# A change to a kernel

A Trainium2 kernel in Tile. Each change is traced through the code before it is run; then its result is given, and at the end why.

## The inputs

From the reference program:

~~~python
D_MODEL = 2048
BATCH = 1
SEQ = 256
DEPTH = 1
BLOCK = 128
N_BRANCH = 4
BRANCH_W = D_MODEL // 4
A_HEADS = 4
A_HD = BRANCH_W // (2 * A_HEADS)
B_WIDTH = BRANCH_W
B_BLOCKS = 8
B_CONV = 4
B_C = 8.0
C_HEADS = 4
C_HD = BRANCH_W // C_HEADS
D_HEADS = 8
D_KV = 2
D_GROUP = D_HEADS // D_KV
D_HD = BRANCH_W // D_HEADS
WINDOW = 128
D_FF = -(-8 * D_MODEL // (3 * 256)) * 256
IN_SIZES = (
    2 * A_HEADS * A_HD, 2 * A_HEADS * A_HD, 2 * A_HEADS * A_HD,
    B_WIDTH, B_WIDTH,
    C_HEADS * C_HD, C_HEADS * C_HD, C_HEADS * C_HD, C_HEADS,
    D_HEADS * D_HD, D_KV * D_HD, D_KV * D_HD,
    N_BRANCH * D_MODEL,
)
IN_COLS = sum(IN_SIZES)
RMS_EPS = 1e-6
NEG_INF = -1e30
kernel_name = 'hybrid_gated_diff_rglru_fox_swa_block'
_drawn_inputs = setup_inputs
def setup_inputs(seed: int = 0) -> dict:
    key = jax.random.key(seed)
    ks = jax.random.split(key, 26)
    f32 = jnp.float32
    def nrm(k, shape, scale):
        return jax.random.normal(k, shape, f32) * scale
    bw = B_WIDTH // B_BLOCKS
    a8 = jax.random.uniform(ks[15], (DEPTH, B_WIDTH), f32, 0.9, 0.999)
    a0 = a8 ** (1.0 / B_C)
    return {
        'x': nrm(ks[0], (BATCH, SEQ, D_MODEL), 1.0),
        'norm_mix': 1.0 + nrm(ks[1], (DEPTH, D_MODEL), 0.02),
        'w_in': nrm(ks[2], (DEPTH, D_MODEL, IN_COLS), D_MODEL ** -0.5),
        'b_gate': nrm(ks[3], (DEPTH, N_BRANCH * D_MODEL), 0.02),
        'diff_lq1': nrm(ks[4], (DEPTH, A_HD), 0.1),
        'diff_lk1': nrm(ks[5], (DEPTH, A_HD), 0.1),
        'diff_lq2': nrm(ks[6], (DEPTH, A_HD), 0.1),
        'diff_lk2': nrm(ks[7], (DEPTH, A_HD), 0.1),
        'diff_subln': 1.0 + nrm(ks[8], (DEPTH, 2 * A_HD), 0.02),
        'lru_conv_w': nrm(ks[9], (DEPTH, B_CONV, B_WIDTH), B_CONV ** -0.5),
        'lru_conv_b': nrm(ks[10], (DEPTH, B_WIDTH), 0.02),
        'lru_wa': nrm(ks[11], (DEPTH, B_BLOCKS, bw, bw), bw ** -0.5),
        'lru_ba': nrm(ks[12], (DEPTH, B_WIDTH), 0.02),
        'lru_wx': nrm(ks[13], (DEPTH, B_BLOCKS, bw, bw), bw ** -0.5),
        'lru_bx': nrm(ks[14], (DEPTH, B_WIDTH), 0.02),
        'lru_lambda': jnp.log(a0) - jnp.log1p(-a0),
        'fox_b_f': 2.0 + nrm(ks[16], (DEPTH, C_HEADS), 0.5),
        'swa_sinks': nrm(ks[17], (DEPTH, D_HEADS), 0.5),
        'w_branch': nrm(ks[18], (DEPTH, N_BRANCH, BRANCH_W, D_MODEL), BRANCH_W ** -0.5),
        'w_out': nrm(ks[19], (DEPTH, D_MODEL, D_MODEL), D_MODEL ** -0.5),
        'norm_ffn': 1.0 + nrm(ks[20], (DEPTH, D_MODEL), 0.02),
        'w_ffn_gate': nrm(ks[21], (DEPTH, D_MODEL, D_FF), D_MODEL ** -0.5),
        'w_ffn_up': nrm(ks[22], (DEPTH, D_MODEL, D_FF), D_MODEL ** -0.5),
        'w_ffn_down': nrm(ks[23], (DEPTH, D_FF, D_MODEL), D_FF ** -0.5),
        'norm_final': 1.0 + nrm(ks[24], (D_MODEL,), 0.02),
    }
def setup_inputs(seed=0):
    import zlib
    import numpy as np
    out = dict(_drawn_inputs(seed))
    spreads = {}
    factors = {'norm_mix': 2.989,
     'b_gate': 8.0,
     'diff_lk1': 4.223,
     'diff_lq2': 4.431,
     'diff_subln': 19.555,
     'lru_ba': 22.145,
     'lru_bx': 46.198,
     'swa_sinks': 44.648,
     'norm_ffn': 4.325,
     'norm_final': 22.847,
     'lru_conv_b': 4.82}
    for name, (base, spread) in spreads.items():
        noise = np.random.default_rng([zlib.crc32(name.encode()), seed]).standard_normal(out[name].shape)
        drawn = base * np.exp(spread * noise) if base else spread * noise
        out[name] = jnp.asarray(drawn.astype(out[name].dtype))
    for name, factor in factors.items():
        out[name] = (out[name] * factor).astype(out[name].dtype)
    return out
~~~

## The kernel

This version passes the check below. Parts that the changes do not touch are left out, as marked.

~~~python
from contextlib import ExitStack
import concourse.bass as bass
import concourse.tile as tile
from concourse import mybir
from concourse.masks import make_identity
from concourse._compat import with_exitstack
F32 = mybir.dt.float32
F32R = mybir.dt.float32r
AF = mybir.ActivationFunctionType
ALU = mybir.AluOpType
AX = mybir.AxisListType
P = 128
S = 256
D = 2048
NKT = D // P
DFF = 5632
NFT = DFF // P
NEG = -1.0e30
EPS = 1.0e-6
LAM_INIT = 0.2
C_AQ, C_AK, C_AV, C_BX, C_BG, C_CQ, C_CK, C_CV, C_CF, C_GZ = (
    0, 512, 1024, 1536, 2048, 2560, 3072, 3584, 4096, 4868)
W_CF = 772
@with_exitstack
def hybrid_block_kernel(
    ctx: ExitStack,
    tc: tile.TileContext,
    x, norm_mix, w_in, b_gate, diff_lq1, diff_lk1, diff_lq2, diff_lk2, diff_subln,
# ... lines 29 to 31 left out
):
# ... lines 33 to 37 left out
    w_out = w_out[0]
    w_fg = w_ffn_gate[0]
    w_fu = w_ffn_up[0]
    w_fd = w_ffn_down[0]
    const = ctx.enter_context(tc.tile_pool(name="const", bufs=1))
    small = ctx.enter_context(tc.tile_pool(name="small", bufs=2))
    wp = ctx.enter_context(tc.tile_pool(name="wp", bufs=4))
    uv = ctx.enter_context(tc.tile_pool(name="uv", bufs=1))
    psa = ctx.enter_context(tc.tile_pool(name="psa", bufs=2, space=bass.MemoryType.PSUM))
    psb = ctx.enter_context(tc.tile_pool(name="psb", bufs=4, space=bass.MemoryType.PSUM))
    def act(o, i, f=AF.Copy, **kw):
        return nc.scalar.activation(o, i, f, **kw)
    def tt(o, a, b, op, eng=None):
        return (eng or nc.vector).tensor_tensor(out=o, in0=a, in1=b, op=op)
    def ts(o, a, s1, s2, op0, op1=None):
        if op1 is None:
            return nc.vector.tensor_scalar(out=o, in0=a, scalar1=s1, scalar2=None, op0=op0)
        return nc.vector.tensor_scalar(out=o, in0=a, scalar1=s1, scalar2=s2, op0=op0, op1=op1)
    def stt(o, a, s, b, op0, op1, **kw):
        return nc.vector.scalar_tensor_tensor(out=o, in0=a, scalar=s, in1=b, op0=op0, op1=op1, **kw)
    def bank():
        return psb.tile([P, 512], F32, tag="ps", name="ps")
    def rd(t):
        return t.bitcast(F32)
    ident = const.tile([P, P], F32, name="ident")
    pg = const.tile([NKT, P], F32, name="pg")
    nc.scalar.dma_start(pg, norm_mix[0].rearrange("(k p) -> k p", p=P))
    make_identity(nc, ident)
    mhalf = const.tile([P, 8], F32, name="mhalf")
    nc.vector.memset(mhalf, -0.5)
    warm = const.tile([P, 8], F32, name="warm")
    act(warm, mhalf, AF.Square)
    def rsqrt(o, ms, n, scale=None):
        t = ms if scale is None else small.tile([P, n], F32, tag=f"rq_t{n}", name="rq_t")
        y = small.tile([P, n], F32, tag=f"rq_y{n}", name="rq_y")
        z = small.tile([P, n], F32, tag=f"rq_z{n}", name="rq_z")
        if scale is not None:
            ts(t, ms, scale, EPS, ALU.mult, ALU.add)
        tt(y, t, mhalf[:, :n], ALU.pow, nc.gpsimd)
        tt(z, y, y, ALU.mult)
        tt(z, z, t, ALU.mult)
        ts(z, z, -0.5, 1.5, ALU.mult, ALU.add)
        tt(o, y, z, ALU.mult)
    def log1p_series(o, e, n):
        t = small.tile([P, n], F32, tag=f"lp_t{n}", name="lp_t")
        z2 = small.tile([P, n], F32, tag=f"lp_z{n}", name="lp_z2")
        acc = small.tile([P, n], F32, tag=f"lp_a{n}", name="lp_a")
        ts(t, e, 2.0, None, ALU.add)
        nc.vector.reciprocal(t, t)
        tt(t, t, e, ALU.mult)
        tt(z2, t, t, ALU.mult)
        ts(acc, z2, 2.0 / 17.0, 2.0 / 15.0, ALU.mult, ALU.add)
        for k in (13, 11, 9, 7, 5, 3, 1):
            tt(acc, acc, z2, ALU.mult)
            ts(acc, acc, 2.0 / k, None, ALU.add)
        tt(o, acc, t, ALU.mult)
    def wpiece(src, nk, n, pin=False):
        raw = wp.tile([P, nk, n], F32, tag="raw", name="raw", bufs=5)
        nc.sync.dma_start(raw, src.rearrange("(k p) n -> p k n", p=P))
        hi = wp.tile([P, nk, n], F32R, tag="whi", name="whi")
        lo = wp.tile([P, nk, n], F32R, tag="wlo", name="wlo")
        ins = (act(hi, raw), tt(lo, raw, rd(hi), ALU.subtract))
        if pin:
            for i in ins:
                tc.keep_in_program_order(i)
        return hi, lo
    def mm3(acc, xh, xl, kt, t, wh, wl, first, last, pin=False):
        a = xh[:, kt, t * P:(t + 1) * P]
        b = xl[:, kt, t * P:(t + 1) * P]
        for x_, w_, st, sp_ in ((a, wh, first, False), (a, wl, False, False), (b, wh, False, last)):
            m = nc.tensor.matmul(acc, x_, w_, start=st, stop=sp_)
            if pin:
                tc.keep_in_program_order(m)
    later = []
    parity = [0]
    def chunk(w, xh, xl, nkt, at=4, tail=0):
        parity[0] ^= 1
        accs = [psa.tile([P, 512], F32, tag=f"acc{parity[0]}", name="acc") for _ in range(2)]
        rest = []
        for k0 in range(0, nkt, 2):
            if k0 == at:
                while later:
                    later.pop(0)()
            hi, lo = wpiece(w[k0 * P:(k0 + 2) * P, :], 2, 512)
            for j in range(2):
                kt = k0 + j
                for t in range(2):
                    if t and kt >= nkt - tail:
                        rest.append((kt, hi[:, j, :], lo[:, j, :]))
                        continue
                    mm3(accs[t], xh, xl, kt, t, hi[:, j, :], lo[:, j, :], kt == 0, kt == nkt - 1,
                        pin=kt >= nkt - tail)
        for kt, h, lo in rest:
            mm3(accs[1], xh, xl, kt, 1, h, lo, kt == 0, kt == nkt - 1, pin=True)
        return accs
    def trans_bank(nat, c0, nblk):
        pt = bank()
        for i in range(nblk):
            for t in range(2):
                nc.tensor.transpose(pt[:, i * S + t * P:i * S + (t + 1) * P],
                                    nat[:, t, (c0 + i) * P:(c0 + i + 1) * P], ident)
        return pt
    def to_T(nat, th, tl, kt0, nblk=4, c0=0, gcol=None, pin=False):
        for i in range(0, nblk, 2):
            pt = trans_bank(nat, c0 + i, 2)
            if gcol is None:
                h = th[:, kt0 + i:kt0 + i + 2, :].rearrange("p a b -> p (a b)")
                lo = tl[:, kt0 + i:kt0 + i + 2, :].rearrange("p a b -> p (a b)")
                act(h, pt)
                tt(lo, pt, rd(h), ALU.subtract)
            else:
                for j in range(2):
                    g = gcol(i + j)
                    ins = (act(th[:, kt0 + i + j, :], pt[:, j * S:(j + 1) * S], scale=g),
                           stt(tl[:, kt0 + i + j, :], pt[:, j * S:(j + 1) * S], g,
                               rd(th[:, kt0 + i + j, :]), ALU.mult, ALU.subtract))
                    if pin:
                        for m in ins:
                            tc.keep_in_program_order(m)
    y12 = ExitStack()
    yp = y12.enter_context(tc.tile_pool(name="yp", bufs=1))
    gx = ExitStack()
    gp = gx.enter_context(tc.tile_pool(name="gp", bufs=2, side="right"))
    att = ExitStack()
    ap_ = att.enter_context(tc.tile_pool(name="attn", bufs=1, side="right"))
    uth = uv.tile([P, NKT, S], F32R, tag="th", name="uth")
    utl = uv.tile([P, NKT, S], F32R, tag="tl", name="utl")
    zb = const.tile([P, 512], mybir.dt.bfloat16, name="zb")
    nc.vector.memset(zb, 0.0)
    warm_ps = bank()
    def pe_warm(n):
        for _ in range(n):
            tc.keep_in_program_order(nc.tensor.matmul(warm_ps, zb[:, :P], zb, start=True, stop=True))
    pe_warm(6)
    ptg = bank()
    nc.tensor.transpose(ptg[:, :NKT], pg, ident[:NKT, :NKT])
    gmix = const.tile([P, NKT], F32, name="gmix")
    nc.vector.tensor_copy(gmix, ptg[:, :NKT])
    ss = small.tile([P, 2, 4], F32, name="ss")
    xq_tiles = []
    accd = [psa.tile([P, 512], F32, tag=f"acc{1 - i // 2}", name="acc") for i in range(4)]
    n1 = W_CF - 512
    def x_load(kt):
        if kt % 4 == 0:
            xq_tiles.append(gp.tile([P, 2, 512], F32, tag="gate" if kt % 8 else "mixed", name="xq"))
        c0 = kt % 4 * P
        nc.sync.dma_start(xq_tiles[-1][:, :, c0:c0 + S],
                          x[:, kt * P:(kt + 2) * P].rearrange("(t p) n -> p t n", p=P))
    def x_trans(kt):
        pt = trans_bank(xq_tiles[kt // 4], kt % 4, 1)[:, :S]
        g = gmix[:, kt:kt + 1]
        tc.keep_in_program_order(act(uth[:, kt, :], pt, scale=g))
        tc.keep_in_program_order(stt(utl[:, kt, :], pt, g, rd(uth[:, kt, :]), ALU.mult, ALU.subtract))
    x_load(0)
    x_trans(0)
    pe_warm(3)
    for kt in range(NKT):
        hi, lo = wpiece(w_in[kt * P:(kt + 1) * P, C_CF:C_CF + W_CF], 1, W_CF, pin=True)
        if kt == 1:
            x_load(2)
        elif kt % 2 == 0 and 2 <= kt < NKT - 2:
            x_load(kt + 2)
        if kt < NKT - 1:
            x_trans(kt + 1)
        for t in range(2):
            mm3(accd[t][:, :n1], uth, utl, kt, t, hi[:, 0, :n1], lo[:, 0, :n1], kt == 0, kt == NKT - 1)
        for t in range(2):
            mm3(accd[2 + t], uth, utl, kt, t, hi[:, 0, n1:], lo[:, 0, n1:], kt == 0, kt == NKT - 1)
        if kt % 4 in (1, 2):
            junk = ap_.tile([P, 512], F32, tag="junk", name="junk")
            q, t = kt // 4, kt % 4 - 1
            tc.keep_in_program_order(act(junk, xq_tiles[q][:, t, :], AF.Square, accum_out=ss[:, t, q:q + 1]))
    pr = ap_.tile([P, P], F32, name="pr")
    nc.gpsimd.memset(pr, 0.0)
# ... lines 212 to 218 left out
    ptp = bank()
    nc.tensor.transpose(ptp[:, :P], pr, ident)
    prm = const.tile([P, 64], F32, name="prm")
    nc.vector.tensor_copy(prm, ptp[:, :64])
    gffn = prm[:, 0:16]
    gsub = small.tile([P, 1], F32, name="gsub", bufs=1)
    ts(gsub, prm[:, 48:49], 1.0 - LAM_INIT, None, ALU.mult)
    wab = ap_.tile([P, 4, P], F32, name="wab")
    wxb = ap_.tile([P, 4, P], F32, name="wxb")
# ... lines 228 to 232 left out
    sinks = ap_.tile([P, 8], F32, name="sinks")
    nc.gpsimd.dma_start(sinks, swa_sinks[0].partition_broadcast(P))
    foxb = ap_.tile([P, 4], F32, name="foxb")
    nc.gpsimd.dma_start(foxb, fox_b_f[0].partition_broadcast(P))
    dl = ap_.tile([P, 4, 64], F32, name="dl")
    for i, v in enumerate((diff_lq1, diff_lq2, diff_lk1, diff_lk2)):
        nc.gpsimd.dma_start(dl[:, i, :], v[0].partition_broadcast(P))
    nba = ap_.tile([P, S], F32, name="nba")
    nc.gpsimd.iota(nba, pattern=[[1, S]], base=-P, channel_multiplier=-1,
                   allow_small_or_imprecise_dtypes=True)
    nc.gpsimd.affine_select(out=nba, in_=nba, pattern=[[-1, S]], compare_op=ALU.is_ge,
                            fill=NEG, base=P, channel_multiplier=1)
    nbd = ap_.tile([P, S], F32, name="nbd")
    nc.gpsimd.affine_select(out=nbd, in_=nba, pattern=[[1, S]], compare_op=ALU.is_ge,
                            fill=NEG, base=-1, channel_multiplier=-1)
    cmask = ap_.tile([P, S], F32, name="cmask")
# ... lines 249 to 251 left out
    tri = ap_.tile([P, S], F32, name="tri")
# ... lines 253 to 255 left out
    hmask = ap_.tile([P, 2], F32, name="hmask")
# ... lines 257 to 261 left out
    ms = small.tile([P, 2], F32, name="ms", bufs=1)
    nc.vector.tensor_reduce(out=ms, in_=ss, axis=AX.X, op=ALU.add)
    rstd = const.tile([P, 2], F32, name="rstd")
    rsqrt(rstd, ms, 2, 1.0 / D)
    rstd8 = const.tile([P, 2], F32, name="rstd8")
    ts(rstd8, rstd, 0.125, None, ALU.mult)
    rstdc = const.tile([P, 2], F32, name="rstdc")
    ts(rstdc, rstd, float(P) ** -0.5, None, ALU.mult)
    def evac_nat(accs, r, tag="nat"):
        t4 = ap_.tile([P, 2, 512], F32, tag=tag, name="nat4", bufs=3 if tag == "nat" else None)
        act(t4[:, 0, :], accs[0], scale=r[:, 0:1])
        ts(t4[:, 1, :], accs[1], r[:, 1:2], None, ALU.mult)
        return t4
    def t4tile(name):
        return ap_.tile([P, 4, S], F32, tag="t4", name=name, bufs=6)
    def qT_of(nat, name):
        qT = t4tile(name)
        for i in (0, 2):
            pt = trans_bank(nat, i, 2)
            act(qT[:, i:i + 2, :].rearrange("p a b -> p (a b)"), pt)
        return qT
    def y_out(yn, n, gcol=None):
        yh = yp.tile([P, 4, S], F32R, tag=f"yh{n}", name="yh")
        yl = yp.tile([P, 4, S], F32R, tag=f"yl{n}", name="yl")
        to_T(yn, yh, yl, 0, gcol=gcol)
        return yh, yl
    def softmax_T(pw, nkt):
        pt = bank()
        for i in range(2):
            for kt in range(nkt):
                nc.tensor.transpose(pt[:, (i * nkt + kt) * P:(i * nkt + kt + 1) * P],
                                    pw[:, i, kt * P:(kt + 1) * P], ident)
        wT = ap_.tile([P, 2, 2 * P], F32, tag="wT", name="wT", bufs=2)
        act(wT[:, :, :nkt * P], pt[:, :2 * nkt * P].rearrange("p (a b) -> p a b", a=2))
        return wT
    cfx = ap_.tile([P, 2, 4], F32, name="cfx")
    dqn = ap_.tile([P, 2, 512], F32, tag="nat", name="dqn", bufs=3)
    dkd = ap_.tile([P, 2, 2, 2, 64], F32, name="dkd")
    dvn = ap_.tile([P, 2, P], F32, name="dvn")
# ... lines 301 to 308 left out
    def branch_D():
        qT = qT_of(dqn, "dqT")
        kp = t4tile("dkp").rearrange("p (g h) s -> p g h s", g=2)
# ... lines 312 to 318 left out
        nsink = ap_.tile([P, 8], F32, name="nsink")
        tc.keep_in_program_order(ts(nsink, sinks, -1.0, None, ALU.mult))
        yn = ap_.tile([P, 2, 512], F32, tag="nat", name="ynD", bufs=3)
        for qb in range(2):
# ... lines 323 to 326 left out
            den = small.tile([P, 8], F32, tag="den", name="den")
            for j in range(4):
# ... lines 329 to 332 left out
                L = ap_.tile([P, 2, S], F32, tag="L", name="L", bufs=4)[:, :, :nk]
# ... lines 334 to 336 left out
                nm = small.tile([P, 2], F32, tag="nm", name="nm")
                nc.vector.tensor_reduce(out=nm, in_=L, axis=AX.X, op=ALU.max, negate=True)
                tt(nm, nm, nsink[:, 2 * j:2 * j + 2], ALU.min)
                sd = small.tile([P, 2], F32, tag="sd", name="sd")
                tt(sd, sinks[:, 2 * j:2 * j + 2], nm, ALU.add)
                act(sd, sd, AF.Exp)
                sm = small.tile([P, 2], F32, tag="sm", name="sm")
# ... lines 344 to 358 left out
    bxn = evac_nat(acc_bx, rstd)
    def to_ch(nat, dst):
        for i in (0, 2):
            pt = trans_bank(nat, i, 2)
            act(dst[:, i:i + 2], pt.rearrange("p (a b) -> p a b", a=2))
    xbp = ap_.tile([P, 4, S + 3], F32, name="xbp")
# ... lines 365 to 372 left out
    sp = small.tile([P, 4], F32, name="sp", bufs=1)
    nl = small.tile([P, 4], F32, name="nl", bufs=1)
# ... lines 375 to 380 left out
    nsp8 = small.tile([P, 4], F32, name="nsp8", bufs=1)
# ... lines 382 to 414 left out
    yBh = yp.tile([P, 4, S], F32R, tag="yh1", name="yh")
    yBl = yp.tile([P, 4, S], F32R, tag="yl1", name="yl")
    act(f4(yBh), f4(gb))
    tt(f4(yBl), f4(gb), rd(f4(yBh)), ALU.subtract)
    nlf = small.tile([P, 8], F32, name="nlf", bufs=1)
    cx = cfx.rearrange("p a b -> p (a b)")
    cneg = small.tile([P, 8], F32, name="cneg", bufs=1)
# ... lines 422 to 432 left out
    ncq = small.tile([P, 8], F32, name="ncq", bufs=1)
    nc.vector.tensor_copy(ncq, pcq[:, 0:8])
    acc = chunk(w_in[:, C_CQ:C_CQ + 512], uth, utl, NKT)
    cqT = qT_of(evac_nat(acc, rstdc), "cqT")
    acc = chunk(w_in[:, C_CK:C_CK + 512], uth, utl, NKT)
    ckT = qT_of(evac_nat(acc, rstd), "ckT")
    acc = chunk(w_in[:, C_CV:C_CV + 512], uth, utl, NKT)
    cvn = evac_nat(acc, rstd)
    def branch_C():
        yn = ap_.tile([P, 2, 512], F32, tag="nat", name="ynC", bufs=3)
        for qb in range(2):
# ... lines 444 to 447 left out
            sm = small.tile([P, 4], F32, tag="smc", name="smc")
            for j in range(2):
                L = ap_.tile([P, 2, S], F32, tag="L", name="L", bufs=4)[:, :, :nk]
                pl = bank()
                for hf in range(2):
                    h = 2 * j + hf
                    o = pl[:, hf * S:hf * S + nk]
                    nc.tensor.matmul(o, cqT[:, h, qb * P:(qb + 1) * P], ckT[:, h, 0:nk],
                                     start=True, stop=False)
                    nc.tensor.matmul(o, nlb[:, h, :], tri[:, 0:nk], start=False, stop=(qb == 0))
                    if qb:
                        nc.tensor.matmul(pl[:, hf * S + P:(hf + 1) * S], nlb[:, 4 + h, :], tri[:, 0:P],
                                         start=False, stop=True)
                    stt(L[:, hf, :], o, ncq[:, 4 * qb + h:4 * qb + h + 1], bias, ALU.subtract, ALU.add)
                nm = small.tile([P, 2], F32, tag="nm", name="nm")
                nc.vector.tensor_reduce(out=nm, in_=L, axis=AX.X, op=ALU.max, negate=True)
                for hf in range(2):
                    act(L[:, hf, :], L[:, hf, :], AF.Exp, bias=nm[:, hf:hf + 1],
                        accum_out=sm[:, 2 * j + hf:2 * j + hf + 1])
                wT = softmax_T(L, nkt)
                for hf in range(2):
                    h = 2 * j + hf
                    for kt in range(nkt):
                        nc.tensor.matmul(py[:, h * P:(h + 1) * P], wT[:, hf, kt * P:(kt + 1) * P],
                                         cvn[:, kt, h * P:(h + 1) * P], start=(kt == 0), stop=(kt == nkt - 1))
            nc.vector.reciprocal(sm, sm)
            tt(yn[:, qb, :].rearrange("p (h d) -> p h d", h=4), py.rearrange("p (h d) -> p h d", h=4),
               sm.unsqueeze(2).to_broadcast([P, 4, P]), ALU.mult)
        return y_out(yn, 2)
    yC = branch_C()
    lamt = small.tile([P, 4], F32, name="lamt", bufs=1)
    tt(dl[:, 0:2, :], dl[:, 0:2, :], dl[:, 2:4, :], ALU.mult)
    nc.vector.tensor_reduce(out=lamt[:, 0:2], in_=dl[:, 0:2, :], axis=AX.X, op=ALU.add)
    act(lamt[:, 0:2], lamt[:, 0:2], AF.Exp)
    tt(lamt[:, 2:3], lamt[:, 1:2], lamt[:, 0:1], ALU.subtract)
    ts(lamt[:, 2:3], lamt[:, 2:3], LAM_INIT, None, ALU.subtract)
    acc = chunk(w_in[:, C_AQ:C_AQ + 512], uth, utl, NKT)
    aqT = qT_of(evac_nat(acc, rstd8), "aqT")
    acc = chunk(w_in[:, C_AK:C_AK + 512], uth, utl, NKT)
    akn = evac_nat(acc, rstd)
    akp = [t4tile("akp").rearrange("p (a b) c -> p a b c", a=2) for _ in range(2)]
    for i in (0, 2):
        pt = trans_bank(akn, i, 2)
        pv = pt.rearrange("p (a b) -> p a b", a=2)
        act(akp[i // 2][:, :, 0, :], pv, scale=hmask[:, 0:1])
        ts(akp[i // 2][:, :, 1, :], pv, hmask[:, 1:2], None, ALU.mult)
    acc = chunk(w_in[:, C_AV:C_AV + 512], uth, utl, NKT)
    avn = evac_nat(acc, rstd)
    def branch_A():
        yn = ap_.tile([P, 2, 512], F32, tag="nat", name="ynA", bufs=3)
        for qb in range(2):
            nk = (qb + 1) * P
            nkt = qb + 1
            bias = nba if qb else nba[:, P:S]
            py = bank()
            sm = small.tile([P, 4, 2], F32, tag="sma", name="sma")
            rc = small.tile([P, 4], F32, tag="rca", name="rca")
            for j in range(2):
                W = ap_.tile([P, 2, S], F32, tag="L", name="W", bufs=4)[:, :, :nk]
                for hf in range(2):
                    h = 2 * j + hf
                    pl = bank()
                    nc.tensor.matmul(pl[:, :2 * nk], aqT[:, h, qb * P:(qb + 1) * P], akp[j][:, hf, :, 0:nk],
                                     start=True, stop=True)
                    L = ap_.tile([P, 2, S], F32, tag="L", name="L", bufs=4)[:, :, :nk]
                    stt(L, bias.unsqueeze(1).to_broadcast([P, 2, nk]), 2.0 ** -(2 * (h + 1)),
                        pl[:, :2 * nk].rearrange("p (a b) -> p a b", a=2), ALU.mult, ALU.add)
                    nm = small.tile([P, 2], F32, tag="nm", name="nm")
                    nc.vector.tensor_reduce(out=nm, in_=L, axis=AX.X, op=ALU.max, negate=True)
                    for m in range(2):
                        act(L[:, m, :], L[:, m, :], AF.Exp, bias=nm[:, m:m + 1], accum_out=sm[:, h, m:m + 1])
                    nc.vector.reciprocal(rc[:, h:h + 1], sm[:, h, 1:2])
                    stt(rc[:, h:h + 1], sm[:, h, 0:1], lamt[:, 2:3], rc[:, h:h + 1], ALU.mult, ALU.mult)
                    stt(W[:, hf, :], L[:, 1, :], rc[:, h:h + 1], L[:, 0, :], ALU.mult, ALU.add)
                wT = softmax_T(W, nkt)
                for hf in range(2):
                    h = 2 * j + hf
                    for kt in range(nkt):
                        nc.tensor.matmul(py[:, h * P:(h + 1) * P], wT[:, hf, kt * P:(kt + 1) * P],
                                         avn[:, kt, h * P:(h + 1) * P], start=(kt == 0), stop=(kt == nkt - 1))
            r0 = small.tile([P, 4], F32, tag="r0a", name="r0a")
            nc.vector.reciprocal(r0, sm[:, :, 0])
            y4 = yn[:, qb, :].rearrange("p (h d) -> p h d", h=4)
            tt(y4, py.rearrange("p (h d) -> p h d", h=4), r0.unsqueeze(2).to_broadcast([P, 4, P]), ALU.mult)
            sq = ap_.tile([P, 512], F32, tag="junk", name="sqa")
            tt(sq, yn[:, qb, :], yn[:, qb, :], ALU.mult, nc.gpsimd)
            m4 = small.tile([P, 4], F32, tag="m4", name="m4")
            nc.vector.tensor_reduce(out=m4, in_=sq.rearrange("p (h d) -> p h d", h=4), axis=AX.X, op=ALU.add)
            rsqrt(r0, m4, 4, 1.0 / P)
            tt(y4, y4, r0.unsqueeze(2).to_broadcast([P, 4, P]), ALU.mult)
        return y_out(yn, 0, gcol=lambda i: gsub)
    yA = branch_A()
    att.close()
    mx = ExitStack()
    mxp = mx.enter_context(tc.tile_pool(name="mxp", bufs=1, side="right"))
    mth = mxp.tile([P, NKT, S], F32R, name="mth")
    mtl = mxp.tile([P, NKT, S], F32R, name="mtl")
# ... lines 545 to 548 left out
    for c, n in units:
        if n == 1:
            mixed_of[c] = gp.tile([P, 2, 512], F32, tag="mixed", name="mixed")
        mixed = mixed_of[c]
        col = n * D + c * 512
        bb = gp.tile([P, 512], F32, tag="bb", name="bb")
        nc.gpsimd.dma_start(bb, b_gate[0, col:col + 512].partition_broadcast(P))
        ag = chunk(w_in[:, C_GZ + col:C_GZ + col + 512], uth, utl, NKT)
        gate = gp.tile([P, 2, 512], F32, tag="gate", name="gate")
        for t in range(2):
            stt(gate[:, t, :], ag[t], rstd[:, t:t + 1], bb, ALU.mult, ALU.add)
        act(gate, gate, AF.Sigmoid)
        pp = chunk(w_branch[n, :, c * 512:(c + 1) * 512], ys[n][0], ys[n][1], 4)
        for t in range(2):
            if n == 1:
                tt(mixed[:, t, :], gate[:, t, :], pp[t], ALU.mult)
            else:
                tt(gate[:, t, :], gate[:, t, :], pp[t], ALU.mult)
                tt(mixed[:, t, :], mixed[:, t, :], gate[:, t, :], ALU.add, nc.gpsimd)
        if n == 0:
            later.append(lambda m=mixed, c=c: to_T(m, mth, mtl, 4 * c))
    y12.close()
    hp = ctx.enter_context(tc.tile_pool(name="hp", bufs=1))
    hn = hp.tile([P, 2, D], F32, name="hn")
    fp = ctx.enter_context(tc.tile_pool(name="fp", bufs=2))
    vth = uv.tile([P, NKT, S], F32R, tag="th", name="vth")
    vtl = uv.tile([P, NKT, S], F32R, tag="tl", name="vtl")
    ss2 = small.tile([P, 2, 4], F32, name="ss2", bufs=1)
    def sumsq(dst, src):
        junk = fp.tile([P, 512], F32, tag="junk", name="junk2", bufs=1)
        act(junk, src, AF.Square, accum_out=dst)
    for c in range(4):
        cs = slice(c * 512, (c + 1) * 512)
        nc.sync.dma_start(hn[:, :, cs], x[:, cs].rearrange("(t p) n -> p t n", p=P))
        acc = chunk(w_out[:, cs], mth, mtl, NKT)
        for t in range(2):
            tt(hn[:, t, cs], hn[:, t, cs], acc[t], ALU.add)
        later.append(lambda c=c, cs=cs: to_T(hn[:, :, cs], vth, vtl, 4 * c,
                                             gcol=lambda i: gffn[:, 4 * c + i:4 * c + i + 1]))
        for t in range(2):
            sumsq(ss2[:, t, c:c + 1], hn[:, t, cs])
    mx.close()
    gx.close()
    rstd2 = const.tile([P, 2], F32, name="rstd2")
    ms2 = small.tile([P, 2], F32, name="ms2", bufs=1)
    nc.vector.tensor_reduce(out=ms2, in_=ss2, axis=AX.X, op=ALU.add)
    rsqrt(rstd2, ms2, 2, 1.0 / D)
    hid = ctx.enter_context(tc.tile_pool(name="hid", bufs=1))
    hth = hid.tile([P, NFT, S], F32R, name="hth")
    htl = hid.tile([P, NFT, S], F32R, name="htl")
    for f in range(DFF // 512):
        fs = slice(f * 512, (f + 1) * 512)
        ag = chunk(w_fg[:, fs], vth, vtl, NKT)
        hd = fp.tile([P, 2, 512], F32, tag="hd", name="hd")
        for t in range(2):
            act(hd[:, t, :], ag[t], AF.Silu, scale=rstd2[:, t:t + 1])
        au = chunk(w_fu[:, fs], vth, vtl, NKT)
        for t in range(2):
            stt(hd[:, t, :], au[t], rstd2[:, t:t + 1], hd[:, t, :], ALU.mult, ALU.mult)
        later.append(lambda hd=hd, f=f: to_T(hd, hth, htl, 4 * f))
    gfin = uv.tile([P, D], F32, tag="th", name="gfin")
    nc.gpsimd.dma_start(gfin, norm_final.partition_broadcast(P))
    ss3 = small.tile([P, 2, 4], F32, name="ss3", bufs=1)
    pre3 = small.tile([P, 2], F32, name="pre3", bufs=1)
    for c in range(4):
        cs = slice(c * 512, (c + 1) * 512)
        acc = chunk(w_fd[:, cs], hth, htl, NFT, tail=8 if c == 3 else 0)
        for t in range(2):
            tt(hn[:, t, cs], hn[:, t, cs], acc[t], ALU.add)
            sumsq(ss3[:, t, c:c + 1], hn[:, t, cs])
            if c < 3:
                tt(hn[:, t, cs], hn[:, t, cs], gfin[:, cs], ALU.mult, nc.gpsimd)
                continue
            ms3, r, z, r3 = (small.tile([P, 1], F32, tag=f"r3{i}", name="r3") for i in range(4))
            stt(ms3, ss3[:, t, 3:4], 1.0 / D, pre3[:, t:t + 1], ALU.mult, ALU.add)
            tt(r, ms3, mhalf[:, 0:1], ALU.pow, nc.gpsimd)
            tc.keep_in_program_order(tt(hn[:, t, cs], hn[:, t, cs], gfin[:, cs], ALU.mult))
            stt(z, ms3, r, r, ALU.mult, ALU.mult)
            ts(z, z, -0.5, 1.5, ALU.mult, ALU.add)
            tt(r3, r, z, ALU.mult)
            for i in range(4):
                o = hn[:, t, i * 512:(i + 1) * 512]
                if i % 2:
                    act(o, o, scale=r3)
                else:
                    ts(o, o, r, z, ALU.mult, ALU.mult)
                nc.sync.dma_start(out[t * P:(t + 1) * P, i * 512:(i + 1) * 512], o)
        if c == 2:
            nc.vector.tensor_reduce(out=pre3, in_=ss3[:, :, 0:3], axis=AX.X, op=ALU.add)
            ts(pre3, pre3, 1.0 / D, EPS, ALU.mult, ALU.add)
_INS = ['x', 'norm_mix', 'w_in', 'b_gate', 'diff_lq1', 'diff_lk1', 'diff_lq2', 'diff_lk2', 'diff_subln',
        'lru_conv_w', 'lru_conv_b', 'lru_wa', 'lru_ba', 'lru_wx', 'lru_bx', 'lru_lambda',
        'fox_b_f', 'swa_sinks', 'w_branch', 'w_out', 'norm_ffn', 'w_ffn_gate', 'w_ffn_up', 'w_ffn_down',
        'norm_final']
_OUTS = [((1, 256, 2048), 'float32')]
def kernel(**inputs):
# ... lines 645 to 648 left out
    from concourse.bass_utils import run_bass_kernel_spmd as _run
    nc = _bacc.Bacc("TRN2", target_bir_lowering=False, num_devices=1)
    arrays, args = {}, []
    for name in _INS:
        a = _np.ascontiguousarray(inputs[name])
        arrays[f"in_{name}_dram"] = a
        args.append(nc.dram_tensor(f"in_{name}_dram", a.shape, _mybir.dt.from_np(a.dtype), kind="ExternalInput").ap())
    for i, (shape, dtype) in enumerate(_OUTS):
        dt = _mybir.dt.from_np(_np.dtype(dtype))
        args.append(nc.dram_tensor(f"out_{i}_dram", shape, dt, kind="ExternalOutput").ap())
    with _tile.TileContext(nc, schedule_with_timeline_sim=True) as tc:
        hybrid_block_kernel(tc, *args)
    r = _run(nc, [arrays], core_ids=[0])
    got = tuple(r.results[0][f"out_{i}_dram"] for i in range(len(_OUTS)))
    return got[0]
~~~

## The check

Each version is built for the chip and then run in the instruction-level simulator with its race detector on. The run must end, and the outputs must be finite and agree with the reference within bounds. A version can fail by a data race, a semaphore race, a deadlock, NaN or inf, wrong values, a read of memory that it has not written, or a refusal by the build. The simulator fills memory that was never written with NaN and refuses most reads of bytes that still belong to an earlier tile. Tile gives a tile its slot at its first write; tiles of one tag take their slots in the order in which the code first writes them, while other ready work may be reordered; a deadlock over slots is found when the kernel is built. The race detector takes semaphore waits and drains, with what follows from them, as order. Queue order serves between TensorE's matmuls and transposes, except in the row-tile case below; on another engine it does not order a compute instruction's write after an earlier compute instruction's read, whatever the distance. It also counts as data races, when nothing orders them, two engines on one PSUM bank and 32-partition quadrant, reads included; two matmuls from different row tiles of one tiling mode into one bank and quadrant; and two Pool instructions in which different Q7 cores both read or both write the same 16 partitions, the cores being counted from each operand's start partition. A wait on an engine's compute instruction covers its earlier compute instructions. Most reads of SBUF or PSUM bytes last written under another tensor's name are refused, padding included.

## Change 1, to the kernel above

~~~diff
--- before.py
+++ after.py
@@ -43,8 +43,9 @@
     small = ctx.enter_context(tc.tile_pool(name="small", bufs=2))
     wp = ctx.enter_context(tc.tile_pool(name="wp", bufs=4))
     uv = ctx.enter_context(tc.tile_pool(name="uv", bufs=1))
-    psa = ctx.enter_context(tc.tile_pool(name="psa", bufs=2, space=bass.MemoryType.PSUM))
-    psb = ctx.enter_context(tc.tile_pool(name="psb", bufs=4, space=bass.MemoryType.PSUM))
+    ps_early = ExitStack()
+    psa = ps_early.enter_context(tc.tile_pool(name="psa", bufs=2, space=bass.MemoryType.PSUM))
+    psb = ps_early.enter_context(tc.tile_pool(name="psb", bufs=4, space=bass.MemoryType.PSUM))
     def act(o, i, f=AF.Copy, **kw):
         return nc.scalar.activation(o, i, f, **kw)
     def tt(o, a, b, op, eng=None):
@@ -55,8 +56,12 @@
         return nc.vector.tensor_scalar(out=o, in0=a, scalar1=s1, scalar2=s2, op0=op0, op1=op1)
     def stt(o, a, s, b, op0, op1, **kw):
         return nc.vector.scalar_tensor_tensor(out=o, in0=a, scalar=s, in1=b, op0=op0, op1=op1, **kw)
+    late = {"psum": None, "turn": 0}
     def bank():
-        return psb.tile([P, 512], F32, tag="ps", name="ps")
+        if late["psum"] is None:
+            return psb.tile([P, 512], F32, tag="ps", name="ps")
+        late["turn"] = (late["turn"] + 1) % 4
+        return late["psum"].tile([P, 512], F32, tag=f"p{(1, 5, 7, 6)[late['turn']]}", name="ps")
     def rd(t):
         return t.bitcast(F32)
     ident = const.tile([P, P], F32, name="ident")
@@ -92,7 +97,7 @@
             ts(acc, acc, 2.0 / k, None, ALU.add)
         tt(o, acc, t, ALU.mult)
     def wpiece(src, nk, n, pin=False):
-        raw = wp.tile([P, nk, n], F32, tag="raw", name="raw", bufs=5)
+        raw = wp.tile([P, nk, n], F32, tag="raw", name="raw", bufs=4)
         nc.sync.dma_start(raw, src.rearrange("(k p) n -> p k n", p=P))
         hi = wp.tile([P, nk, n], F32R, tag="whi", name="whi")
         lo = wp.tile([P, nk, n], F32R, tag="wlo", name="wlo")
@@ -137,7 +142,7 @@
                 nc.tensor.transpose(pt[:, i * S + t * P:i * S + (t + 1) * P],
                                     nat[:, t, (c0 + i) * P:(c0 + i + 1) * P], ident)
         return pt
-    def to_T(nat, th, tl, kt0, nblk=4, c0=0, gcol=None, pin=False):
+    def to_T(nat, th, tl, kt0, nblk=4, c0=0, gcol=None, pin=False, also=None):
         for i in range(0, nblk, 2):
             pt = trans_bank(nat, c0 + i, 2)
             if gcol is None:
@@ -146,6 +151,12 @@
                 act(h, pt)
                 tt(lo, pt, rd(h), ALU.subtract)
             else:
+                if also is not None and (kt0 + i) // 2 in also[0]:
+                    s_i = also[0].index((kt0 + i) // 2)
+                    v = late["tmp"].tile([P, 512], F32, tag="u1", name="sv").rearrange("p (a b) -> p a b", a=2)
+                    for j in range(2):
+                        act(v[:, j, :], pt[:, j * S:(j + 1) * S], scale=gcol(i + j))
+                    s_sums(v, also[1][:, s_i], also[2][:, s_i])
                 for j in range(2):
                     g = gcol(i + j)
                     ins = (act(th[:, kt0 + i + j, :], pt[:, j * S:(j + 1) * S], scale=g),
@@ -154,6 +165,85 @@
                     if pin:
                         for m in ins:
                             tc.keep_in_program_order(m)
+    def s_sums(v, sh, sl):
+        w = late["tmp"].tile([P, 512], F32, tag="u0", name="ssum").rearrange("p (a b) -> p a b", a=4)
+        a11, a21, a12, a22 = v[:, 0, 0:P], v[:, 0, P:S], v[:, 1, 0:P], v[:, 1, P:S]
+        tt(w[:, 0, :], a21, a22, ALU.subtract)
+        tt(w[:, 1, :], w[:, 0, :], a11, ALU.subtract)
+        tt(w[:, 2, :], a11, a21, ALU.subtract)
+        tt(w[:, 3, :], a12, w[:, 1, :], ALU.add)
+        act(sh, w)
+        tt(sl, w, rd(sh), ALU.subtract)
+    def mm3s(acc, a, w, first, last, pin=False):
+        for x_, w_, st, sp_ in ((a[0], w[0], first, False), (a[0], w[1], False, False), (a[1], w[0], False, last)):
+            m = nc.tensor.matmul(acc, x_, w_, start=st, stop=sp_)
+            if pin:
+                tc.keep_in_program_order(m)
+    def s_weights(wl, wr, kp, sx):
+        rows = slice(kp * 2 * P, (kp + 1) * 2 * P)
+        x_ = sx.tile([P, 4, 512], F32, tag="sx", name="sx", bufs=2)
+        nc.sync.dma_start(x_[:, 0:2, :], wr[rows, :].rearrange("(k p) n -> p k n", p=P))
+        nc.sync.dma_start(x_[:, 2:4, :], wl[rows, :].rearrange("(k p) n -> p k n", p=P))
+        e = sx.tile([P, 3, 512], F32, tag="se", name="se", bufs=1)
+        h, lo = (sx.tile([P, 4, 512], F32R, tag=t, name=t, bufs=2) for t in ("sh", "sl"))
+        eh, el = (sx.tile([P, 3, 512], F32R, tag=t, name=t, bufs=2) for t in ("seh", "sel"))
+        tt(e[:, 0, :], x_[:, 0, :], x_[:, 1, :], ALU.add)
+        tt(x_[:, 0, :], x_[:, 0, :], x_[:, 2, :], ALU.add)
+        tt(e[:, 1, :], x_[:, 0, :], x_[:, 1, :], ALU.add)
+        tt(e[:, 2, :], e[:, 1, :], x_[:, 3, :], ALU.add)
+        act(h, x_)
+        tt(lo, x_, rd(h), ALU.subtract)
+        act(eh, e)
+        tt(el, e, rd(eh), ALU.subtract)
+        t1, r2, l1, l2 = ((h[:, i, :], lo[:, i, :]) for i in range(4))
+        t3, t2, t4 = ((eh[:, i, :], el[:, i, :]) for i in range(3))
+        return l1, l2, r2, t1, t2, t3, t4
+    def pair(wl, wr, nkp, skps, a_of, sx, mid, split=0):
+        pq = late["psum"]
+        names = (1, 5, 7, 6, 2, 3, 4, 8) if skps else (2, 3, 4, 8)
+        b = {i: pq.tile([P, 512], F32, tag=f"p{i}", name=f"p{i}") for i in names}
+        left = {2: nkp * 2 - len(skps), 3: nkp * 2 - len(skps), 4: nkp * 2 - len(skps), 8: 2 * (nkp - len(skps))}
+        for i in (1, 5, 6, 7):
+            left[i] = len(skps)
+        begun = set()
+        def go(i, a, w, pin=False):
+            left[i] -= 1
+            mm3s(b[i], a, w, i not in begun, left[i] == 0, pin)
+            begun.add(i)
+        held = []
+        for kp in range(nkp):
+            blk, sums = a_of(kp, kp in skps)
+            if kp in skps:
+                l1, l2, r2, t1, t2, t3, t4 = s_weights(wl, wr, kp, sx)
+                go(1, blk(0, 0), l1)
+                go(5, sums(0), t1)
+                go(7, sums(2), t3)
+                go(6, sums(1), t2)
+                go(2, blk(1, 0), l2)
+                go(3, sums(3), r2)
+                go(4, blk(1, 1), t4)
+                if kp == skps[-1]:
+                    mid(b)
+                continue
+            if not skps and kp == 2:
+                mid(b)
+            rows = slice(kp * 2 * P, (kp + 1) * 2 * P)
+            lh, ll = wpiece(wl[rows, :], 2, 512)
+            rh, rl = wpiece(wr[rows, :], 2, 512)
+            todo = [(i, [(blk(j, t), (wh[:, j, :], wl_[:, j, :])) for j in range(2)])
+                    for i, t, wh, wl_ in ((2, 0, lh, ll), (3, 0, rh, rl), (4, 1, lh, ll), (8, 1, rh, rl))]
+            if kp >= nkp - split:
+                held.append(todo)
+                continue
+            for i, prods in todo:
+                for a, w in prods:
+                    go(i, a, w)
+        for q in range(4):
+            for todo in held:
+                i, prods = todo[q]
+                for a, w in prods:
+                    go(i, a, w, pin=True)
+        return b
     y12 = ExitStack()
     yp = y12.enter_context(tc.tile_pool(name="yp", bufs=1))
     gx = ExitStack()
@@ -570,12 +660,16 @@
     y12.close()
     hp = ctx.enter_context(tc.tile_pool(name="hp", bufs=1))
     hn = hp.tile([P, 2, D], F32, name="hn")
-    fp = ctx.enter_context(tc.tile_pool(name="fp", bufs=2))
+    fp = ctx.enter_context(tc.tile_pool(name="fp", bufs=1))
+    FS = (0, 3, 5)
+    late["tmp"] = fp
+    vsh = fp.tile([P, len(FS), 4, P], F32R, name="vsh")
+    vsl = fp.tile([P, len(FS), 4, P], F32R, name="vsl")
     vth = uv.tile([P, NKT, S], F32R, tag="th", name="vth")
     vtl = uv.tile([P, NKT, S], F32R, tag="tl", name="vtl")
     ss2 = small.tile([P, 2, 4], F32, name="ss2", bufs=1)
     def sumsq(dst, src):
-        junk = fp.tile([P, 512], F32, tag="junk", name="junk2", bufs=1)
+        junk = fp.tile([P, 512], F32, tag="u2", name="junk2", bufs=1)
         act(junk, src, AF.Square, accum_out=dst)
     for c in range(4):
         cs = slice(c * 512, (c + 1) * 512)
@@ -583,7 +677,7 @@
         acc = chunk(w_out[:, cs], mth, mtl, NKT)
         for t in range(2):
             tt(hn[:, t, cs], hn[:, t, cs], acc[t], ALU.add)
-        later.append(lambda c=c, cs=cs: to_T(hn[:, :, cs], vth, vtl, 4 * c,
+        later.append(lambda c=c, cs=cs: to_T(hn[:, :, cs], vth, vtl, 4 * c, also=(FS, vsh, vsl),
                                              gcol=lambda i: gffn[:, 4 * c + i:4 * c + i + 1]))
         for t in range(2):
             sumsq(ss2[:, t, c:c + 1], hn[:, t, cs])
@@ -593,36 +687,100 @@
     ms2 = small.tile([P, 2], F32, name="ms2", bufs=1)
     nc.vector.tensor_reduce(out=ms2, in_=ss2, axis=AX.X, op=ALU.add)
     rsqrt(rstd2, ms2, 2, 1.0 / D)
-    hid = ctx.enter_context(tc.tile_pool(name="hid", bufs=1))
-    hth = hid.tile([P, NFT, S], F32R, name="hth")
-    htl = hid.tile([P, NFT, S], F32R, name="htl")
+    ps_early.close()
+    late["psum"] = ctx.enter_context(tc.tile_pool(name="pq", bufs=1, space=bass.MemoryType.PSUM))
+    sx = ctx.enter_context(tc.tile_pool(name="sxp", bufs=1))
+    dr = ctx.enter_context(tc.tile_pool(name="dr", bufs=1, space=bass.MemoryType.DRAM))
+    hid = []
+    def hid_out(hd, f):
+        hs = fp.tile([P, 4, S], F32, tag="hs", name="hs")
+        for i in (0, 2):
+            pt = trans_bank(hd, i, 2)
+            act(hs[:, i:i + 2, :].rearrange("p a b -> p (a b)"), pt)
+        d = dr.tile([P, 4, S], F32, name=f"hid{f}")
+        nc.gpsimd.dma_start(d, hs)
+        hid.append(d)
+    def v_of(kp, with_sums):
+        def blk(j, t):
+            o = slice(t * P, (t + 1) * P)
+            return vth[:, 2 * kp + j, o], vtl[:, 2 * kp + j, o]
+        def sums(i):
+            q = FS.index(kp)
+            return vsh[:, q, i, :], vsl[:, q, i, :]
+        return blk, sums
+    def mid_sums(b):
+        u = [fp.tile([P, 512], F32, tag=f"u{i}", name="u") for i in range(4)]
+        act(u[0], b[1])
+        tt(u[2], u[0], b[6], ALU.add)
+        tt(u[1], u[2], b[7], ALU.add)
+        tt(u[2], b[5], u[2], ALU.subtract)
+        tt(u[3], b[5], u[1], ALU.subtract)
+        return u
+    def run_later():
+        while later:
+            later.pop(0)()
     for f in range(DFF // 512):
         fs = slice(f * 512, (f + 1) * 512)
-        ag = chunk(w_fg[:, fs], vth, vtl, NKT)
+        kept = []
+        def mid(b):
+            kept.extend(mid_sums(b))
+            run_later()
+        b = pair(w_fg[:, fs], w_fu[:, fs], NKT // 2, FS[:2] if f == 0 else FS, v_of, sx, mid, split=1)
         hd = fp.tile([P, 2, 512], F32, tag="hd", name="hd")
         for t in range(2):
-            act(hd[:, t, :], ag[t], AF.Silu, scale=rstd2[:, t:t + 1])
-        au = chunk(w_fu[:, fs], vth, vtl, NKT)
-        for t in range(2):
-            stt(hd[:, t, :], au[t], rstd2[:, t:t + 1], hd[:, t, :], ALU.mult, ALU.mult)
-        later.append(lambda hd=hd, f=f: to_T(hd, hth, htl, 4 * f))
+            tt(hd[:, t, :], kept[t], b[(2, 4)[t]], ALU.add)
+            act(hd[:, t, :], hd[:, t, :], AF.Silu, scale=rstd2[:, t:t + 1])
+            tt(kept[2 + t], kept[2 + t], b[(3, 8)[t]], ALU.add)
+            stt(hd[:, t, :], kept[2 + t], rstd2[:, t:t + 1], hd[:, t, :], ALU.mult, ALU.mult)
+        later.append(lambda hd=hd, f=f: hid_out(hd, f))
     gfin = uv.tile([P, D], F32, tag="th", name="gfin")
     nc.gpsimd.dma_start(gfin, norm_final.partition_broadcast(P))
     ss3 = small.tile([P, 2, 4], F32, name="ss3", bufs=1)
     pre3 = small.tile([P, 2], F32, name="pre3", bufs=1)
-    for c in range(4):
-        cs = slice(c * 512, (c + 1) * 512)
-        acc = chunk(w_fd[:, cs], hth, htl, NFT, tail=8 if c == 3 else 0)
+    ah = uv.tile([P, 4, 2, 2 * S], F32R, tag="tl", name="ah")
+    DS = (0, 3, 6, 9, 12)
+    hv = {}
+    def h_of(kp, with_sums):
+        if kp % 2 == 0:
+            hv[0] = fp.tile([P, 4, S], F32, tag=("hs", "hd")[kp // 2 % 2], name="hv")
+            nc.sync.dma_start(hv[0], hid[kp // 2])
+        v = hv[0][:, kp % 2 * 2:kp % 2 * 2 + 2, :]
+        q = kp % 4
+        act(ah[:, q, 0, :], v.rearrange("p a b -> p (a b)"))
+        tt(ah[:, q, 1, :], v.rearrange("p a b -> p (a b)"), rd(ah[:, q, 0, :]), ALU.subtract)
+        if with_sums:
+            i = DS.index(kp) % len(FS)
+            s_sums(v, hsh[:, i], hsl[:, i])
+        def blk(j, t):
+            o = slice(j * S + t * P, j * S + (t + 1) * P)
+            return ah[:, q, 0, o], ah[:, q, 1, o]
+        return blk, lambda n: (hsh[:, i, n, :], hsl[:, i, n, :])
+    hsh, hsl = vsh, vsl
+    for cc in range(2):
+        cols = [slice((2 * cc + i) * 512, (2 * cc + i + 1) * 512) for i in range(2)]
+        def mid(b):
+            u = mid_sums(b)
+            for t in range(2):
+                for i in range(2):
+                    o = hn[:, t, cols[i]]
+                    tt(o, o, u[2 * i + t], ALU.add)
+            run_later()
+        b = pair(w_fd[:, cols[0]], w_fd[:, cols[1]], NFT // 2, DS, h_of, sx, mid, split=2 if cc else 1)
         for t in range(2):
-            tt(hn[:, t, cs], hn[:, t, cs], acc[t], ALU.add)
-            sumsq(ss3[:, t, c:c + 1], hn[:, t, cs])
-            if c < 3:
-                tt(hn[:, t, cs], hn[:, t, cs], gfin[:, cs], ALU.mult, nc.gpsimd)
+            for i in range(2):
+                o = hn[:, t, cols[i]]
+                tt(o, o, b[((2, 3), (4, 8))[t][i]], ALU.add)
+                sumsq(ss3[:, t, 2 * cc + i:2 * cc + i + 1], o)
+                if cc == 0 or i == 0:
+                    tt(o, o, gfin[:, cols[i]], ALU.mult, nc.gpsimd)
+            if cc == 0:
                 continue
-            ms3, r, z, r3 = (small.tile([P, 1], F32, tag=f"r3{i}", name="r3") for i in range(4))
-            stt(ms3, ss3[:, t, 3:4], 1.0 / D, pre3[:, t:t + 1], ALU.mult, ALU.add)
+            ms3, r, z, r3, p3 = (small.tile([P, 1], F32, tag=f"r3{i}", name="r3") for i in range(5))
+            nc.vector.tensor_reduce(out=p3, in_=ss3[:, t, 0:3], axis=AX.X, op=ALU.add)
+            ts(p3, p3, 1.0 / D, EPS, ALU.mult, ALU.add)
+            stt(ms3, ss3[:, t, 3:4], 1.0 / D, p3, ALU.mult, ALU.add)
             tt(r, ms3, mhalf[:, 0:1], ALU.pow, nc.gpsimd)
-            tc.keep_in_program_order(tt(hn[:, t, cs], hn[:, t, cs], gfin[:, cs], ALU.mult))
+            tc.keep_in_program_order(tt(o, o, gfin[:, cols[1]], ALU.mult))
             stt(z, ms3, r, r, ALU.mult, ALU.mult)
             ts(z, z, -0.5, 1.5, ALU.mult, ALU.add)
             tt(r3, r, z, ALU.mult)
@@ -633,9 +791,6 @@
                 else:
                     ts(o, o, r, z, ALU.mult, ALU.mult)
                 nc.sync.dma_start(out[t * P:(t + 1) * P, i * 512:(i + 1) * 512], o)
-        if c == 2:
-            nc.vector.tensor_reduce(out=pre3, in_=ss3[:, :, 0:3], axis=AX.X, op=ALU.add)
-            ts(pre3, pre3, 1.0 / D, EPS, ALU.mult, ALU.add)
 _INS = ['x', 'norm_mix', 'w_in', 'b_gate', 'diff_lq1', 'diff_lk1', 'diff_lq2', 'diff_lk2', 'diff_subln',
         'lru_conv_w', 'lru_conv_b', 'lru_wa', 'lru_ba', 'lru_wx', 'lru_bx', 'lru_lambda',
         'fox_b_f', 'swa_sinks', 'w_branch', 'w_out', 'norm_ffn', 'w_ffn_gate', 'w_ffn_up', 'w_ffn_down',
~~~

### Trace

1. Hunks in diff order.
   - PSUM pools `psa`, `psb` move into `ps_early`. `bank()` gains a late mode using tags p1, p5, p7, p6.
   - `wpiece`: `raw` goes from 5 slots to 4.
   - `to_T` gains `also`, with temporaries u1 and u0.
   - New helpers are `s_sums`, `mm3s`, `s_weights` and `pair` (seven-product block multiply, banks p1 to p8).
   - `fp` goes to one slot per tag and gains `vsh`, `vsl`; `junk2` moves to tag u2.
   - `ps_early` closes and pools `pq`, `sxp`, `dr` open. `hth`/`htl` are replaced by DRAM tiles `hid{f}`.
   - The gate/up loop uses `pair`, and `hid_out` is deferred through `later`.
   - The down projection uses `pair` with `h_of`, which reloads `hid` into tags "hs" and "hd". `ah` takes tag "tl".
   - The final norm computes `p3` per row block; the old `pre3` block goes.

2. Is the algebra right? With a11, a21, a12, a22 and weights l1, l2, r1, r2, `s_sums` gives S1 = a21−a22, S2 = S1−a11, S3 = a11−a21, S4 = a12+S2. `s_weights` gives t1 = r1+l1, t3 = r1+r2, t2 = t1+r2, t4 = t2+l2.
   - u0 = a11·l1, and adding bank 2 (a12·l2) gives the left block for t=0.
   - u1 = P1+P6+P7 = a21·l1 − a22·t2. Adding bank 4 (a22·t4) leaves a21·l1 + a22·l2.
   - u2 = P5−P1−P6 = a11·r1 + (a11−a21+a22)·r2. Adding bank 3 (S4·r2) leaves a11·r1 + a12·r2.
   - u3 = P5−u1 = a21·r1 + a22·r2, complete without bank 8.
   
   All four blocks agree with an ordinary product. The in-place `tt(u[2], b[5], u[2], ...)` comes after u1 has read u2.

3. Do start and stop flags match? For f=1, nkp=8 and three pairs are fast, so `left[2]` = 13. The fast pairs give 3 calls and the five plain pairs give 10, which is 13. `left[8]` = 10 likewise. The down pass has nkp=22 and five fast pairs: 39 = 5+34. Each bank gets one start and one stop, and each product has its own 2 KiB bank, so no group's `first_mm` clears another's bits (the Trainium skill's PSUM page).

4. Are the operands legal? In `mid_sums`, u0 is copied to SBUF by ScalarE first, and each VectorE op then has at most one PSUM input. The Pool ops read only SBUF: `o`, `gfin`, `ms3` and `mhalf`.

5. PSUM space: eight tags of one bank, after `ps_early.close()`, make 8 banks. The `to_T` closure of w_out chunk 3 is still pending at the close, but it calls `bank()` only when popped, and by then `late["psum"]` is set. It pops in f=0's `mid` at kp=3 and writes kt 12 to 15, first needed at kp=6. The pairs 0, 3, 5 in FS fall in chunks c=0, 1, 2, so `vsh` is written before f=0 or f=1 reads it.

6. SBUF in the last phase, in bytes per partition.
   - `wp`: 3·4·4096 = 49152.
   - `uv`: 32768.
   - `hp`: 16384.
   - `fp`: 12288 for vsh/vsl + 8192 for u0 to u3 + 8192 for hs and hd = 28672.
   - `sxp`: 16384 + 6144 + 32768 + 24576 = 79872.
   
   The sum is 206848. Against about 208 KiB, about 6,000 bytes remain. The printed `const` tiles come to about 2560 and the printed `small` tags to about 2144. That fits by about 1,300 bytes; omitted lines may add small tags, so no refusal can be read from the printed lines.

7. Slots of the gate/up loop. `hd` of trip f is written at the end of trip f. Its last readers are the transposes of `hid_out(hd, f)`, issued from `run_later()` in trip f+1's `mid`. `hd` of trip f+1 is written after that `mid`. For f=0, 1 and 9 the single "hd" slot is freed before its next writer in code order. u0 to u3 are read out before the next `mid` writes them; `to_T` for c=3 touches kp 6 and 7, not in FS, so it takes neither u0 nor u1 there.

8. What is pending after f=10? The last statement of that trip is `later.append(lambda hd=hd, f=f: hid_out(hd, f))`. Between it and the `cc` loop stand `gfin`, `ss3`, `pre3`, `ah`, `DS`, `hv`, `h_of` and `hsh, hsl = vsh, vsl`. None of them calls `run_later()`. So `hd` of f=10 still holds the one "hd" slot when the down pass starts.

9. When is it flushed? In cc=0, `mid` runs under `if kp == skps[-1]`, and `skps` is DS, so at kp=12. As a data question: is `hid[10]` in the list when it is indexed? `hid[kp // 2]` reaches 10 at kp=20, after 12, so the list index is fine.

10. Which slots does `h_of` take before kp=12? `tag=("hs", "hd")[kp // 2 % 2]`.
    - kp=0 gives "hs". Its previous holder is the `hs` of hid_out(9), stored to DRAM in trip 10, so it is freed.
    - kp=2 gives 2//2%2 = 1, tag "hd". Its first write is `nc.sync.dma_start(hv[0], hid[1])`.
    
    The "hd" tag has one slot (`fp` is now `bufs=1`). That write therefore needs `hd` of f=10 released, and the release comes only after all accessors of that tile, the transposes of `hid_out(hd, 10)` among them.

11. Can those transposes run before the load at kp=2? They read `hd` and `ident`, and write a bank from `bank()`, which is one of p1, p5, p7, p6. Those four tags have one slot each, and cc=0's `pair` has its own tiles there, first written at kp=0, ahead of the `bank()` tiles in code order. A `bank()` tile gets its slot only when the pair's tile is released, after `mid_sums`. `mid_sums` needs bank contents finished by the kp=12 products, and these include kp=3: `go(1, blk(0, 0), l1)` reads `ah`, which `act(ah[:, q, 0, :], ...)` fills from the `hv` loaded at kp=2.

12. The circle is then: load of `hv` at kp=2 → release of `hd` (f=10) → transposes in `hid_out` → banks p1/p5/p7/p6 → `mid_sums` at kp=12 → product at kp=3 → `ah` of kp=3 → load of `hv` at kp=2. Reordering of ready work cannot open it, since every arc is a data dependence or a slot release, and slots of a tag go in code order.

13. Remaining places. `gfin` waits for `vth`, whose readers all precede it. `ah` replaces `vtl` in the same way. Its four q quarters are overwritten four pairs later, and the held pairs (at most two, kp 20 and 21) sit in different quarters from each other, with no later trip writing before they are issued. `p3` is formed from `ss3[:, t, 0:3]` after all three sums of that t exist: two from cc=0 and i=0 of cc=1.

14. Weighing: the arithmetic, the flags and the operands hold, and space appears to fit. The slot circle on tag "hd" is met on every schedule and is found when the kernel is built, before any value is computed. The forecast is a deadlock.

Verdict before the run: it deadlocks (chance of passing: 4 in 100).

### Result

The version deadlocked.

~~~text
DeadlockException: Deadlock detected!
Tile hv_10204 (needed by I-10205, InstDMACopy from kernel.py::746) is waiting for a slot of tag 'hd' of pool 'fp' (bufs=1); all of that tag's slots are held by hd_10096.
Tile sx_11079 (needed by I-11080, InstDMACopy from kernel.py::185) is waiting for a slot of tag 'sx' (without tag= or offset=, a tile's tag is its name) of pool 'sxp' (bufs=2); all of that tag's slots are held by sx_10503, sx_10629.
Tile ps_10680 (needed by I-10681, InstMatmult from kernel.py::142) is waiting for a slot of tag 'p6' of pool 'pq' (bufs=1); all of that tag's slots are held by p6_10113.
Tile ps_10686 (needed by I-10687, InstMatmult from kernel.py::142) is waiting for a slot of tag 'p1' of pool 'pq' (bufs=1); all of that tag's slots are held by p1_10110.
Tile whi_10334 (needed by I-10336, InstActivation from kernel.py::50) is waiting for a slot of tag 'whi' (without tag= or offset=, a tile's tag is its name) of pool 'wp' (bufs=4); all of that tag's slots are held by whi_10210, whi_10216, whi_10296, whi_10302.
Tile raw_10458 (needed by I-10459, InstDMACopy from kernel.py::101) is waiting for a slot of tag 'raw' (without tag= or offset=, a tile's tag is its name) of pool 'wp' (bufs=4); all of that tag's slots are held by raw_10332, raw_10338, raw_10418, raw_10424.
Tile hv_10618 (needed by I-10619, InstDMACopy from kernel.py::746) is waiting for a slot of tag 'hs' of pool 'fp' (bufs=1); all of that tag's slots are held by hv_10454.
Tile se_10632 (needed by I-10637, InstTensorTensor from kernel.py::52) is waiting for a slot of tag 'se' (without tag= or offset=, a tile's tag is its name) of pool 'sxp' (bufs=1); all of that tag's slots are held by se_10506.
Tile sh_10507 (needed by I-10515, InstActivation from kernel.py::50) is waiting for a slot of tag 'sh' (without tag= or offset=, a tile's tag is its name) of pool 'sxp' (bufs=2); all of that tag's slots are held by sh_10257, sh_10383.
[cut]
~~~

## Trying a fix

Step 12 found this circle: `hv_10204`, the kp=2 load, waits for `hd_10096`; its transposes `ps_10680` and `ps_10686` wait for `p6_10113` and `p1_10110`. The message is cut. A repair must flush `later` before the down pass claims either tag.

~~~diff
--- before.py
+++ after.py
@@ -734,4 +734,5 @@
             stt(hd[:, t, :], kept[2 + t], rstd2[:, t:t + 1], hd[:, t, :], ALU.mult, ALU.mult)
         later.append(lambda hd=hd, f=f: hid_out(hd, f))
+    run_later()
     gfin = uv.tile([P, D], F32, tag="th", name="gfin")
     nc.gpsimd.dma_start(gfin, norm_final.partition_broadcast(P))
~~~

The last `hid_out` now takes its two banks after trip 10's `mid_sums` and before the down pass writes its own, so `hd` is released before the kp=2 load. `hid[10]` is still appended last, and `hs` passes on in code order. No tile or byte is added. The later `run_later()` finds an empty list. The remaining risk is a fault that the deadlock hid: the bounds, or a race in the down pass, never simulated so far. Chance of passing: 85 in 100.

The patched version passed the check.

The run confirms that flushing `later` ahead of the down pass opens the circle, and that no fault the check sees lay behind it; it was not run on a chip. The patch cures the fault. It fixes an order: the last transposes now precede the pass's first writes of p6 and p1, and its kp=0 load waits for the last `hs`. "A repair must flush" is too strong: keeping the down pass's loads ahead of its `mid` (kp=2, 6 and 10) off "hd" would also open the circle. Moving the kp=2 load alone would not, because the kp=6 load takes "hd" too and the kp=6 products come before `mid_sums`.

## Why change 1 failed

The deciding rule is Tile's: a slot goes to the next tile of a tag only after every accessor of the earlier one, and slots of a tag go in code order. The check's text states the order of slots; the message and the code show the waits.

Before the change the down pass took no "hd" tile, and `bank()` had its own pool `psb`, apart from the accumulators in `psa`. A deferred transpose therefore never waited for an unfinished sum.

On a chip. The build stops while the instructions are being ordered, so no program exists and nothing reaches a chip.

The trace in hindsight. The forecast was right. Steps 8 to 12 decided it, and they hold: step 10 named the tag and the tile, step 11 the banks. Recounted: 206848 bytes in step 6, 13 and 39 calls in step 3, the four block identities in step 2, kp=12 for the down `mid`.

Step 6 left open whether omitted `small` tags fit: the patched version keeps these pools, adds no tag, and passes, so the space suffices. That pass also supports steps 2, 3, 4 and 13 in the simulator. The message is cut, so the arc through the kp=3 product rests on the code.

To carry over. When a later loop borrows a tag, check whether a deferred closure still has to read the old tile, and whether the banks that closure needs are held by accumulators that wait on the borrowing load.
